# A change to a kernel

A Trainium2 kernel in Tile. Each change is traced through the code before it is run; then its result is given, and at the end why.

## The inputs

From the reference program:

~~~python
D_MODEL = 1024
BATCH = 1
SEQ = 1024
DEPTH = 2
GRID_W = 64
CTX_LEN = 256
N_ATT_HEADS = 4
ATT_HEAD_DIM = 64
ATT_V_DIM = 2 * ATT_HEAD_DIM
QK_WIDTH = N_ATT_HEADS * 2 * ATT_HEAD_DIM
ATT_WIDTH = N_ATT_HEADS * ATT_V_DIM
CONV_WIDTH = D_MODEL // 4
CONV_WIDTH_K = 3
FOURIER_WIDTH = D_MODEL // 4
FOURIER_GROUPS = 4
FOURIER_GROUP_DIM = FOURIER_WIDTH // FOURIER_GROUPS
MIX_WIDTH = ATT_WIDTH + CONV_WIDTH + FOURIER_WIDTH
IN_WIDTH = 2 * QK_WIDTH + ATT_WIDTH + 3 * CONV_WIDTH + FOURIER_WIDTH
SPLITS = (QK_WIDTH, 2 * QK_WIDTH, 2 * QK_WIDTH + ATT_WIDTH,
          2 * QK_WIDTH + ATT_WIDTH + CONV_WIDTH,
          2 * QK_WIDTH + ATT_WIDTH + 2 * CONV_WIDTH,
          2 * QK_WIDTH + ATT_WIDTH + 3 * CONV_WIDTH)
D_FF = 4 * D_MODEL
Q_BLOCK = 128
ROPE_BASE = 10000.0
LN_EPS = 1e-5
RMS_EPS = 1e-5
DEEPNORM_ALPHA = (2 * DEPTH) ** 0.25
DEEPNORM_BETA = (8 * DEPTH) ** -0.25
kernel_name = "hymba_diffattn_conv_fnet_deepnorm_trunk"
def setup_inputs(seed: int = 0) -> dict:
    key = jax.random.key(seed)
    ks = jax.random.split(key, 20)
    f32 = jnp.float32
    D = D_MODEL
    x = jax.random.normal(ks[0], (BATCH, SEQ, D), f32)
    c = jax.random.normal(ks[1], (BATCH, D), f32)
    ctx = jax.random.normal(ks[2], (BATCH, CTX_LEN, D), f32)
    c_ctx = jax.random.normal(ks[3], (D,), f32)
    w_mod = jax.random.normal(ks[4], (DEPTH, D, 6 * D), f32) * D ** -0.5
    b_mod = jax.random.normal(ks[5], (DEPTH, 6 * D), f32) * 0.02
    col_scale = jnp.ones((IN_WIDTH,), f32).at[2 * QK_WIDTH:2 * QK_WIDTH + ATT_WIDTH].set(DEEPNORM_BETA)
    w_in = jax.random.normal(ks[6], (DEPTH, D, IN_WIDTH), f32) * D ** -0.5 * col_scale
    diff_lambda = jax.random.normal(ks[7], (DEPTH, 4, ATT_HEAD_DIM), f32) * 0.1
    subln_w = 1.0 + 0.02 * jax.random.normal(ks[8], (DEPTH, ATT_V_DIM), f32)
    conv_w = jax.random.normal(ks[9], (DEPTH, CONV_WIDTH_K, CONV_WIDTH), f32) * CONV_WIDTH_K ** -0.5
    conv_b = jax.random.normal(ks[10], (DEPTH, CONV_WIDTH), f32) * 0.02
    w_out = jax.random.normal(ks[11], (DEPTH, MIX_WIDTH, D), f32) * MIX_WIDTH ** -0.5 * DEEPNORM_BETA
    ln1_g = 1.0 + 0.02 * jax.random.normal(ks[12], (DEPTH, D), f32)
    ln1_b = 0.02 * jax.random.normal(ks[13], (DEPTH, D), f32)
    w_up = jax.random.normal(ks[14], (DEPTH, D, D_FF), f32) * D ** -0.5 * DEEPNORM_BETA
    w_down = jax.random.normal(ks[15], (DEPTH, D_FF, D), f32) * D_FF ** -0.5 * DEEPNORM_BETA
    ln2_g = 1.0 + 0.02 * jax.random.normal(ks[16], (DEPTH, D), f32)
    ln2_b = 0.02 * jax.random.normal(ks[17], (DEPTH, D), f32)
    return {"x": x, "c": c, "ctx": ctx, "c_ctx": c_ctx, "w_mod": w_mod, "b_mod": b_mod,
            "w_in": w_in, "diff_lambda": diff_lambda, "subln_w": subln_w, "conv_w": conv_w,
            "conv_b": conv_b, "w_out": w_out, "ln1_g": ln1_g, "ln1_b": ln1_b, "w_up": w_up,
            "w_down": w_down, "ln2_g": ln2_g, "ln2_b": ln2_b}
def setup_inputs(seed=0):
    import zlib
    import numpy as np
    out = dict(_drawn_inputs(seed))
    spreads = {}
    factors = {'b_mod': 2.808, 'diff_lambda': 3.539, 'subln_w': 8.0, 'conv_b': 8.0}
    for name, (base, spread) in spreads.items():
        noise = np.random.default_rng([zlib.crc32(name.encode()), seed]).standard_normal(out[name].shape)
        drawn = base * np.exp(spread * noise) if base else spread * noise
        out[name] = __import__('jax').numpy.asarray(drawn.astype(out[name].dtype))
    for name, factor in factors.items():
        out[name] = (out[name] * factor).astype(out[name].dtype)
    return out
~~~

## The kernel

This version passes the check below. Parts that the changes do not touch are left out, as marked.

~~~python
import math
import numpy as np
import concourse.bacc as bacc
import concourse.bass as bass
import concourse.tile as tile
from concourse import mybir
from concourse.bass_utils import run_bass_kernel_spmd
F32 = mybir.dt.float32
F32R = mybir.dt.float32r
AF = mybir.ActivationFunctionType
ALU = mybir.AluOpType
AX = mybir.AxisListType
PSUM = bass.MemoryType.PSUM
DRAM = bass.MemoryType.DRAM
D = 1024
SEQ = 1024
CTX = 256
TOK = SEQ + CTX
DEPTH = 2
NH = 4
FF = 4096
KT = D // 128
NFF = FF // 128
ALPHA = (2 * DEPTH) ** 0.25
SCALE = 64 ** -0.5
LN_EPS = 1e-5
RMS_EPS = 1e-5
Q0, K0, U0, GB0, GC0, FB0 = 0, 4, 8, 10, 12, 14
REST = [(0, 2), (0, 3), (0, 4), (0, 5), (1, 0), (1, 1), (1, 2), (1, 3), (1, 4), (1, 5)]
NREST0 = 3
ORDER = ["k0 u0 u1 F k2 q0 c0 g0 k1 v0 c1 q1 q2 g1 q3 k3 v1", "k0 q0 v0 F u0 c0 g0 k1 q1 u1 c1 g1 k2 q2 k3 q3 v1"]
WQ = 2
BG = 4
DB = (1, 4, 5, 6, 7, 8)
UO = (0, 1, 1, 2, 3, 4, 4, 5)
UE = (0, 0, 1, 2, 3, 3, 4, 5)
RY = 1
PRE = 4
BGD = 1
PREK = 5
BGS = 3
FT = 0
MIXD = 512
WO = ((4, 0), (4, 1), (6, 0), (6, 1))
MANA = None
LAG = 3
HLOAD = (4, 1)
VLOAD = (2, 0)
SLICES = (3, 5, 8)
SQ = 'scalar'
# ... lines 51 to 106 left out
def chunks(n):
    out = []
    c = 0
    while c < n:
        out.append((c, min(512, n - c)))
        c += 512
    return out
class Prog:
    def __init__(self, nc, tc, a, out, pools):
        self.nc, self.tc, self.a, self.out = nc, tc, a, out
        self.cp, self.sp, self.pp, self.dp = pools
        self.n = 0
        self.wsrc, self.wrdy = [], []
        self.WQ = 2
        self.sq = getattr(nc, SQ)
        self.bg = []
        self.modtail = []
        self.tailp = self.p1
        self.tailq = []
    def nm(self, s):
        self.n += 1
        return f"{s}_{self.n}"
    def s5(self, dt=F32, shape=(128, 1280)):
        return self.sp.tile(list(shape), dt, tag="s5", bufs=self.N5, name=self.nm("a"))
    def s4(self, dt=F32, shape=(128, 1024)):
        return self.sp.tile(list(shape), dt, tag="s4", bufs=self.N4, name=self.nm("b"))
    def sm(self, shape, dt=F32, bufs=4, tag=None):
        tag = tag or "sm" + "x".join(map(str, shape))
        return self.cp.tile(list(shape), dt, tag=tag, bufs=bufs, name=self.nm("c"))
    def cst(self, shape, dt=F32):
        n = self.nm("k")
        return self.cp.tile(list(shape), dt, tag=n, bufs=1, name=n)
    def p3(self):
        t = self.pp.tile([128, 3, 512], F32, tag="p3", bufs=2, name=self.nm("p"))
        return t.rearrange("p a b -> p (a b)")
    def p1(self):
        return self.pp.tile([128, 512], F32, tag="p1", bufs=2, name=self.nm("q"))
    def dr(self, shape, dt=F32):
        n = self.nm("d")
        return self.dp.tile(list(shape), dt, tag=n, bufs=1, name=n)
    def load(self, dst, src):
        if dst.dtype == F32R:
            dst = dst.bitcast(F32)
        self.last_load = self.nc.sync.dma_start(dst, src).ins
    def store(self, dst, src):
        if src.dtype == F32R:
            src = src.bitcast(F32)
        self.sq.dma_start(dst, src)
    def lo(self, out, x, hi, eng=None):
        (eng or self.nc.vector).tensor_tensor(out, x, hi, op=ALU.subtract)
    def mm3(self, out, lh, ll, rh, rl, start, stop):
        mm = self.nc.tensor.matmul
        mm(out, lh, rh, start=start, stop=False)
        mm(out, lh, rl, start=False, stop=False)
        mm(out, ll, rh, start=False, stop=stop)
    def wq_push(self, src, shape, los=None):
        self.wsrc.append((src, shape, los))
    def wq_fill(self, depth):
        while self.wsrc and len(self.wrdy) < depth:
            src, shape, los = self.wsrc.pop(0)
            self.wrdy.append(self.wblock(src, shape, los=los))
    def wget(self):
        self.wq_fill(1)
        return self.wrdy.pop(0)
    def run_bg(self, n):
        while n > 0 and self.bg:
            try:
                n -= next(self.bg[0])
            except StopIteration:
                self.bg.pop(0)
    def flush_bg(self):
        while self.bg:
            self.run_bg(1)
        while self.modtail:
            self.tailq.append(self.modtail.pop(0))
        self.flush_tails()
# ... lines 183 to 202 left out
    def small_loads(self):
        self.ident = self.cst([128, 128])
        self.cw = self.cst([128, 2, 2, 4])
        self.lnc = self.cst([128, 2, 4, KT])
        self.sub = self.cst([128, 2])
        for t, n in ((self.cw, "cw"), (self.lnc, "lnc"), (self.sub, "sub"), (self.ident, "id")):
            self.load(t, self.a[n])
# ... lines 210 to 226 left out
    def mod_jobs(self, idx):
# ... lines 228 to 231 left out
        def job(q, kt):
            cs = slice(256 * q, 256 * q + 256)
            def load():
                w = self.sp.tile([128, 2, 256], F32, tag="mw", bufs=2, name=self.nm("w"))
                with self.tc.issue_after(self.anchor):
                    self.load(w, self.a["wmr"][idx, :, kt:kt + 2, cs])
                return w
            def run(w):
                if kt == 0:
                    acc[q] = {v: self.sp.tile([128, 256], F32, tag="ma", bufs=4, name=self.nm("m")) for v in vecs}
                for v in vecs:
# ... lines 243 to 249 left out
                    if v == 0:
                        yield
                if kt == 4 and self.modtail:
                    self.tailq.append(self.modtail.pop(0))
# ... lines 254 to 261 left out
    def mod_rest(self, idx):
        for load, run in self.mod_jobs(idx):
            for _ in run(load()):
                pass
            self.flush_tails()
            yield 1
    def flush_tails(self):
        while self.tailq:
            for _ in self.tailq.pop(0):
                pass
    def stream(self, jobs):
        w = jobs[0][0]()
        for i, (_, run) in enumerate(jobs):
            nx = jobs[i + 1][0]() if i + 1 < len(jobs) else None
            yield from run(w)
            w = nx
            yield 1
    def mod_tail(self, l, ch, q, acc, rows):
        nc = self.nc
# ... lines 281 to 283 left out
        for v, a in acc.items():
            ps[v] = self.tailp()
            if ch in (2, 5):
                nc.tensor.matmul(ps[v][0:2, 0:256], self.one, a, start=True, stop=True)
            else:
                for i in range(2):
                    nc.tensor.matmul(ps[v][:, 2 * i:2 * i + 2], a[:, 128 * i:128 * i + 128], self.one,
                                     start=True, stop=True)
        yield
        for v in acc:
            if ch in (2, 5):
# ... lines 295 to 303 left out
    def fold(self, l, which, lc, ch, vecs):
        nc = self.nc
        A = self.cst([128, 2, KT])
        B = self.cst([128, 2, KT])
        for v in vecs:
            nc.vector.tensor_tensor(A[:, v], self.lnc[:, lc, which], self.modc[:, l, ch + 1, v], op=ALU.mult)
            nc.vector.tensor_tensor(B[:, v], self.lnc[:, lc, which + 1], self.modc[:, l, ch + 1, v], op=ALU.mult)
            nc.vector.tensor_tensor(B[:, v], B[:, v], self.modc[:, l, ch, v], op=ALU.add)
        return A, B
    def first_xmod(self):
        nc = self.nc
        X, raw, wm, pm, rs = [], {}, {}, {}, {}
        def loads(k):
            if k < KT:
                raw[k] = [self.s4(F32, [128, 4, 256]) for _ in range(2)] + [self.s5()]
                for i in range(2):
                    self.load(raw[k][i], self.a["wm01"][k, :, 4 * i:4 * i + 4])
                self.load(raw[k][2], self.a["xT"][k])
        def conv(k):
            if k < KT:
                wm[k] = []
                for i in range(2):
                    hi, lo = self.s4(F32R, [128, 4, 256]), self.s4(F32R, [128, 4, 256])
                    nc.scalar.copy(hi, raw[k][i])
                    self.lo(lo, raw[k][i], hi)
                    wm[k].append((hi, lo))
        def mod(k):
            ps = pm[k] = self.p1()
            w = wm.pop(k)
            for kt in range(KT):
                for i in range(2):
                    nc.tensor.matmul(ps[0:4, 0:256], self.sHL[:, kt], w[kt // 4][i][:, kt % 4],
                                     start=kt == 0 and i == 0, stop=kt == KT - 1 and i == 1)
            rs[k] = self.sm([4, 256], bufs=4, tag="row")
            nc.scalar.copy(rs[k], ps[0:4, 0:256])
        def fold(k):
            pt = self.p1()
            for i in range(2):
                nc.tensor.matmul(pt[:, 2 * i:2 * i + 2], rs[k][:, 128 * i:128 * i + 128], self.fold4,
                                 start=True, stop=True)
            for i in range(2):
                nc.vector.tensor_scalar(self.modc[:, 0, i, :, k], pt[:, 2 * i:2 * i + 2],
# ... lines 346 to 358 left out
        def part(kt, b):
            for c, w in chunks(TOK):
                self.mm3(ps[b][:, c:c + w], W[b][0][:, kt], W[b][1][:, kt], X[kt][0][:, c:c + w],
                         X[kt][1][:, c:c + w], kt == 0, kt == KT - 1)
# ... lines 363 to 370 left out
        W = []
        for i in range(KT + 2):
# ... lines 373 to 375 left out
            if i == 1:
                W = [self.wget(), self.wget()]
# ... lines 378 to 385 left out
    def wblock(self, src, shape, eng=None, los=None):
        raw = self.s4(F32, shape)
        self.load(raw, src)
        hi = self.s4(F32R, shape)
        lo = (los or self.s4)(F32R, shape)
        self.nc.scalar.copy(hi, raw)
        self.lo(lo, raw, hi, eng)
        return hi, lo
    def proj(self, X, n, bg=0):
        wh, wl = self.wget()
        self.wq_fill(self.WQ)
        ps = self.p3()
        for c, w in chunks(n):
            if bg:
                self.run_bg(1)
            for kt in range(KT):
                xh, xl = X[kt]
                self.mm3(ps[:, c:c + w], wh[:, kt], wl[:, kt], xh[:, c:c + w], xl[:, c:c + w],
                         kt == 0, kt == KT - 1)
        return ps
    def pre(self, X, groups, per, ahead=0):
# ... lines 407 to 409 left out
        for g in groups:
            if g is None:
                yield True
                continue
            c, w = g
            for i in range(2):
                if ps[i] is None:
                    ps[i] = self.p3()
                for kt in range(KT):
# ... lines 419 to 421 left out
                    if kt % per == per - 1:
                        yield False
        self.ready = ps
    def qk(self, ps, n, h, key):
# ... lines 426 to 445 left out
    def vproj(self, X, l, pair):
# ... lines 447 to 449 left out
        for t in range(TOK // 128):
# ... lines 451 to 460 left out
            else:
                nc.vector.tensor_copy(v[:, 1], ps[:, :256])
                self.store(self.Vd[pair][:, t - 1:t + 1], v)
            yield
    def mt_store(self, kt, hi, lo, n):
        g, i = self.MTG[kt]
        self.store(self.MT[g][0][i, :, :n], hi[:, :n])
        self.store(self.MT[g][1][i, :, :n], lo[:, :n])
    def mix_out(self, x, kt, n):
        hi = self.s5(F32R)
        lo = self.s5(F32R)
        self.nc.scalar.copy(hi[:, :n], x[:, :n])
        self.lo(lo[:, :n], x[:, :n], hi[:, :n])
        self.mt_store(kt, hi, lo, n)
    def conv_u(self, X, n):
        z = self.s5()
        ps = self.proj(X, n)
        self.nc.scalar.copy(z[:, :n], ps[:, :n])
        return z
# ... lines 480 to 493 left out
    def conv_gb(self, X, b, n, y):
        ps = self.proj(X, n)
        self.nc.vector.tensor_tensor(y[:, :n], ps[:, :n], y[:, :n], op=ALU.mult)
        self.mix_out(y, 4 + b, n)
    def fourier1(self, PS, n):
# ... lines 499 to 501 left out
        F = []
# ... lines 503 to 506 left out
        for b in range(2):
# ... lines 508 to 511 left out
            R = self.s5(F32, [128, 10, 128])
# ... lines 513 to 576 left out
                                 j == 0, j == 1)
            h, lw = self.s5(F32R), self.s5(F32R)
            for s, e, nn in ((0, SEQ, 8), (SEQ, n, 2)):
                if e > s:
                    pv = po[:, s:e].rearrange("p (r s) -> p r s", r=nn)
                    hv = h[:, s:e].rearrange("p (s r) -> p r s", r=nn)
                    lv = lw[:, s:e].rearrange("p (s r) -> p r s", r=nn)
                    nc.scalar.copy(hv, pv)
                    self.lo(lv, pv, hv)
            self.mt_store(6 + b, h, lw, n)
    def in_proj(self, X, l, PS=None):
        if MANA:
            with self.tc.manual_schedule(engines=MANA):
                self.in_proj_units(X, l, PS)
        else:
            self.in_proj_units(X, l, PS)
    def in_push(self, l):
        wi = self.a["wi"][l]
        units = self.units = ORDER[l].split()
        base = {"f": FB0, "k": K0, "q": Q0, "u": U0, "c": GC0, "g": GB0}
        for u in (["f0", "f1"] if l else []) + units:
            if u == "F":
                continue
            b = int(u[1])
            if u[0] == "v":
                for i in range(2):
                    self.wq_push(self.a["wv"][l, b, :, 4 * i:4 * i + 4], [128, 4, 256])
            else:
                self.wq_push(wi[base[u[0]] + b], [128, KT, 128])
    def in_proj_units(self, X, l, PS):
        n = TOK if l == 0 else SEQ
        self.WQ = WQ
        self.qkd = {}
        self.Vd = [self.dr([128, 10, 256]) for _ in range(2)]
        self.MTG = {4: (0, 0), 5: (0, 1), 6: (0, 2), 7: (0, 3), 0: (1, 0), 1: (1, 1), 2: (1, 2), 3: (2, 0)}
        self.MT = [[self.dr([c, 128, TOK]) for _ in range(2)] for c in (4, 3, 1)]
        self.bg = [self.mod_rest(i) for i in (range(NREST0) if l == 0 else ())]
        if l == 0:
            self.in_push(l)
        units = self.units
        self.wq_fill(2)
        self.fourier1(PS if l == 0 else self.ready, n)
        st = {}
        for u in units:
            if u == units[-2]:
                self.heads = {0: self.head_load(0, l)}
            if u == "F":
                self.fourier2(n)
                continue
            b = int(u[1])
            if u[0] in "kq":
                if u == "k0":
                    self.rc = self.s4()
                    self.load(self.rc, self.a["rc"])
                    self.rs = self.s4()
                    self.load(self.rs, self.a["rs"])
                m = TOK if u[0] == "k" else n
                self.qk(self.proj(X, m), m, b, u[0])
            elif u == "v0":
                for _ in self.vproj(X, l, 0):
                    pass
            elif u[0] == "u":
                st["z", b] = self.conv_u(X, n)
            elif u[0] == "c":
                st["y", b] = self.conv_gc(X, l, b, n, st["z", b])
            elif u[0] == "g":
                self.conv_gb(X, b, n, st["y", b])
            self.run_bg(BG if u != "v0" else 2 * BG)
        self.flush_bg()
        self.v1 = self.vproj(X, l, 1)
    def v_load(self, h):
        v = self.s4(F32, [128, 8, 128]), self.s4(F32, [128, 2, 128])
        c = slice(128 * (h % 2), 128 * (h % 2) + 128)
        self.load(v[0], self.Vd[h // 2][:, :8, c])
        self.load(v[1], self.Vd[h // 2][:, 8:, c])
        return v
    def head_load(self, h, l):
        n = TOK if l == 0 else SEQ
        qh, ql = self.qkd[("q", h)]
        kh, kl = self.qkd[("k", h)]
        Q, K = [], []
        for p in range(2):
            r = slice(64 * p, 64 * p + 64)
            q = self.s5(F32R)
            self.load(q[0:64, :n], qh[r, :n])
            self.load(q[64:128, :n], ql[r, :n])
            k = self.s5(F32R), self.s5(F32R)
            for i in range(2):
                self.load(k[0][64 * i:64 * i + 64], kh[r])
                self.load(k[1][64 * i:64 * i + 64], kl[r])
            Q.append(q)
            K.append(k)
        return Q, K
    def att_S(self, h, qb, keys, p):
        nc = self.nc
        Q, K = self.heads[h]
        k0 = 128 * keys[0]
        nkey = 128 * len(keys)
        qs = slice(128 * qb, 128 * qb + 128)
        ps = self.p3()
        for c, w in chunks(nkey):
            ks = slice(k0 + c, k0 + c + w)
            nc.tensor.matmul(ps[:, c:c + w], Q[p][:, qs], K[p][0][:, ks], start=True, stop=False)
            nc.tensor.matmul(ps[:, c:c + w], Q[p][:, qs], K[p][1][:, ks], start=False, stop=True)
        mx = self.sm([128, 1], bufs=16)
        nc.vector.reduce_max(mx, ps[:, :nkey], axis=AX.X, negate=True)
        return ps, mx
    def att_X(self, ps, mx, nkey, s):
        e = self.s5()
        self.nc.scalar.activation(e[:, :nkey], ps[:, :nkey], AF.Exp, bias=mx, accum_out=s)
        return e
    def att_mix(self, l, nkey, E, S):
        nc = self.nc
        cf = self.sm([128, 1], bufs=16)
        nc.vector.reciprocal(cf, S[1])
        nc.vector.scalar_tensor_tensor(cf, cf, self.nlam[:, l:l + 1], S[0], op0=ALU.mult, op1=ALU.mult)
        w = MIXD if nkey > 256 else 256
        if w:
            nc.vector.scalar_tensor_tensor(E[0][:, :w], E[1][:, :w], cf, E[0][:, :w], op0=ALU.mult, op1=ALU.add)
        if nkey > w:
            r = slice(w, nkey)
            nc.gpsimd.tensor_scalar(E[1][:, r], E[1][:, r], cf, 0.0, op0=ALU.mult, op1=ALU.add)
            nc.gpsimd.tensor_tensor(E[0][:, r], E[1][:, r], E[0][:, r], op=ALU.add)
    def att_T(self, nk, E, aT, b, g):
        nc = self.nc
        w = min(4, nk - 4 * g)
        pt = self.p1().rearrange("p (a q) -> p a q", q=128)
        for i in range(w):
            c = 128 * (4 * g + i)
            nc.tensor.transpose(pt[:, i], E[0][:, c:c + 128], self.ident)
        yield
        bs = slice(128 * b, 128 * b + 128)
        if g == 2:
            nc.vector.tensor_copy(aT[g][:, :w, bs], pt[:, :w])
        else:
            nc.scalar.copy(aT[g][:, :w, bs], pt[:, :w])
    def att_AV(self, h, qb, keys, aT, oT):
        nc = self.nc
        V = self.vh[h]
        nk = len(keys)
        po = self.p1()[:, :256]
        for i, kt in enumerate(keys):
            nc.tensor.matmul(po, V[kt // 8][:, kt % 8], aT[i // 4][:, i % 4], start=i == 0, stop=i == nk - 1)
            if i + 1 in SLICES:
                yield
        yield True
        nc.scalar.copy(oT[:, 128 * qb:128 * qb + 256], po)
    def att_stat(self, n, oT, sums, m, split=False):
        nc = self.nc
        nb = n // 128
        sq = self.s5()
        if split:
            for c, w in chunks(n):
                s = slice(c, c + w)
                if c == 512:
                    nc.scalar.activation(sq[:, s], oT[:, s], AF.Square)
                else:
                    nc.vector.tensor_tensor(sq[:, s], oT[:, s], oT[:, s], op=ALU.mult)
        else:
            nc.gpsimd.tensor_tensor(sq[:, :n], oT[:, :n], oT[:, :n], op=ALU.mult)
        yield
        ps = self.p1()
        for t in range(nb):
            c = slice(128 * t, 128 * t + 128)
            nc.tensor.matmul(ps[:, 2 * t:2 * t + 2], sq[:, c], self.one, start=True, stop=True)
        pv = ps[:, 0:2 * nb].rearrange("p (t two) -> p t two", two=2)[:, :, 0]
        ms = m[:, :nb]
        nc.vector.scalar_tensor_tensor(ms, sums[:, :nb], RMS_EPS, sums[:, :nb], op0=ALU.mult, op1=ALU.mult)
        nc.vector.scalar_tensor_tensor(ms, pv, 1.0 / 128, ms, op0=ALU.mult, op1=ALU.add)
        nc.gpsimd.tensor_tensor(ms, ms, self.mhalf[:, :nb], op=ALU.pow)
        yield
    def att_fin(self, l, h, oT, sums, m):
        nc = self.nc
        n = TOK if l == 0 else SEQ
        nb = n // 128
        yield from self.att_stat(n, oT, sums, m)
        pt = self.p1()
        nc.tensor.transpose(pt[0:nb, 0:128], m[:, :nb], self.ident)
        mr = self.sm([10, 128], bufs=4, tag="row")
        nc.vector.tensor_copy(mr[0:nb], pt[0:nb, 0:128])
        yield
        dm = self.dr([10, 128])
        self.store(dm[0:nb], mr[0:nb])
        mb = self.s5()
        self.load(mb[:, :n], dm.rearrange("a b -> (a b)")[None, :n].to_broadcast([128, n]))
        yield
        nc.gpsimd.tensor_tensor(oT[:, :n], oT[:, :n], mb[:, :n], op=ALU.mult)
        yield
        yield
        hi = self.s5(F32R)
        lo = self.s5(F32R)
        nc.scalar.activation(hi[:, :n], oT[:, :n], AF.Copy, scale=self.sub[:, l:l + 1])
        yield
        nc.vector.scalar_tensor_tensor(lo[:, :n], oT[:, :n], self.sub[:, l:l + 1], hi[:, :n],
                                       op0=ALU.mult, op1=ALU.subtract)
        yield
        self.mt_store(h, hi, lo, n)
    def att_last(self, l, oT, sums, m):
        nc = self.nc
        n = TOK if l == 0 else SEQ
        for _ in self.att_stat(n, oT, sums, m, True):
            pass
        hi, lo = self.last
        for c, w in chunks(n):
            pt = self.p1()
            for i in range(w // 128):
                t = c // 128 + i
                nc.tensor.transpose(pt[:, 128 * i:128 * i + 128], m[:, t:t + 1].to_broadcast([128, 128]),
                                    self.ident)
            cs = slice(c, c + w)
            nc.vector.scalar_tensor_tensor(oT[:, cs], oT[:, cs], self.sub[:, l:l + 1], pt[:, :w],
                                           op0=ALU.mult, op1=ALU.mult)
            nc.scalar.copy(hi[:, cs], oT[:, cs])
            self.lo(lo[:, cs], oT[:, cs], hi[:, cs])
            yield
    def attention(self, l):
        with self.tc.manual_schedule():
            self.attention_steps(l)
    def attention_steps(self, l):
        jobs = []
        for h in range(NH):
            groups = [(2 * j, range(0, 10)) for j in range(4)]
            if l == 0:
                groups.insert(3, (8, range(8, 10)))
            for gi, (qb, keys) in enumerate(groups):
                for b in range(2):
                    jobs.append((h, qb, keys, b, gi == 0 and b == 0, gi == len(groups) - 1 and b == 1))
        st = {}
        tails = []
        self.vh = {}
        def run_tails():
            for f in list(tails):
                try:
                    next(f)
                except StopIteration:
                    tails.remove(f)
        def v1(k):
            for _ in range(k):
                try:
                    next(self.v1)
                except StopIteration:
                    pass
        N = len(jobs)
        avq = []
        v1(2)
        def av():
            if avq and next(avq[0]):
                tails.append(avq.pop(0))
        for i in range(N + LAG + 1):
            T, L = [], []
            k = i - LAG
            if 0 <= k < N:
                kh, kqb, kkeys, kb, _, klast = jobs[k]
                nk = len(kkeys)
                if kb == 0:
                    st["aT", kh, kqb] = [self.s4(F32, [128, 4, 256]) for _ in range((nk + 3) // 4)]
                E = st[k][0]
                T = [self.att_T(nk, E, st["aT", kh, kqb], kb, g) for g in range((nk + 3) // 4)]
            def t(g):
                if g < len(T):
                    next(T[g])
            def c(g):
                if g < len(T):
                    next(T[g], None)
            if i < N:
                h, qb, keys, b, first, last = jobs[i]
                nkey = 128 * len(keys)
                if first:
                    st["h", h] = (self.s5(), self.sm([128, 10], bufs=3, tag="sums"),
                                  self.sm([128, 10], bufs=3, tag="mrow"))
                sums = st["h", h][1]
                S = [sums[:, qb + b:qb + b + 1], self.sm([128, 1], bufs=16)]
            run_tails()
            if i < N:
                a0 = self.att_S(h, qb + b, keys, 0)
            if i == 0:
                v1(4)
            if i == 1:
                v1(4)
                for kt in range(KT):
                    self.wq_push(self.a["wo"][l, kt], [128, D], self.s5)
                self.vh[0] = self.v_load(0)
            t(0)
            av()
            c(0)
            if i < N:
                e0 = self.att_X(*a0, nkey, S[0])
            if 0 < i <= N:
                self.att_mix(l, 128 * len(jobs[i - 1][2]), *st[i - 1])
            if i < N:
                a1 = self.att_S(h, qb + b, keys, 1)
            t(1)
            av()
            t(2)
            c(1)
            if i < N:
                e1 = self.att_X(*a1, nkey, S[1])
                st[i] = (e0, e1), S
            c(2)
            if i < N:
                if h + 1 < NH:
                    if (qb, b) == HLOAD:
                        self.heads[h + 1] = self.head_load(h + 1, l)
                    if (qb, b) == VLOAD:
                        self.vh[h + 1] = self.v_load(h + 1)
                if h == NH - 1 and (qb, b) in WO:
                    self.wq_fill(1 + len(self.wrdy))
            if 0 <= k < N:
                st.pop(k)
                if kb == 1:
                    avq.append(self.att_AV(kh, kqb, kkeys, st.pop(("aT", kh, kqb)), st["h", kh][0]))
                elif kh and kqb == 2:
                    tails.append(self.att_fin(l, kh - 1, *st["h", kh - 1]))
        while avq:
            av()
        self.wq_fill(8)
        self.tails = tails
        self.last = self.s5(F32R), self.s5(F32R)
        self.fin = self.att_last(l, *st["h", NH - 1])
    def stats(self, y):
        nc = self.nc
        st = self.sm([128, 2, 6], bufs=3)
        for i in range(2):
            nc.vector.bn_stats(st[:, i], y[:, 512 * i:512 * i + 512])
        mv = self.sm([128, 2], bufs=4, tag="mv")
        nc.vector.bn_aggr(mv, st)
        r = self.sm([128, 1], bufs=16)
        nc.vector.tensor_scalar(r, mv[:, 1:2], LN_EPS, None, op0=ALU.add)
        nc.gpsimd.tensor_tensor(r, r, self.mhalf[:, 0:1], op=ALU.pow)
        m = self.sm([128, 1], bufs=16)
        nc.vector.scalar_tensor_tensor(m, mv[:, 0:1], -1.0, r, op0=ALU.mult, op1=ALU.mult)
        return r, m, mv[:, 0:1]
    def layernorm(self, y):
        r, m, _ = self.stats(y)
        self.nc.scalar.activation(y, y, AF.Identity, bias=m, scale=r)
    def bcast(self, ap):
        t = self.s4()
        self.load(t, ap.to_broadcast([128, D]))
        return t
    def to_T(self, ys, A, B, v, X, t0):
        nc = self.nc
        w = 128 * len(ys)
        for kp in range(KT // 2):
            pt = self.p1()
            tmp = self.s4(F32, [128, 512])
            for k in range(2):
                kt = 2 * kp + k
                for i, y in enumerate(ys):
                    nc.tensor.transpose(pt[:, w * k + 128 * i:w * k + 128 * i + 128],
                                        y[:, 128 * kt:128 * kt + 128], self.ident)
            for k in range(2):
                kt = 2 * kp + k
                hi, lo = X[kt]
                sl = slice(t0, t0 + w)
                pk = pt[:, w * k:w * k + w]
                tk = tmp[:, w * k:w * k + w]
                nc.scalar.activation(hi[:, sl], pk, AF.Identity, bias=B[:, v, kt:kt + 1],
                                     scale=A[:, v, kt:kt + 1])
                if k:
                    nc.vector.tensor_scalar(tk, pk, A[:, v, kt:kt + 1], B[:, v, kt:kt + 1],
                                            op0=ALU.mult, op1=ALU.add)
                else:
                    nc.scalar.activation(tk, pk, AF.Identity, bias=B[:, v, kt:kt + 1],
                                         scale=A[:, v, kt:kt + 1])
                self.lo(lo[:, sl], tk, hi[:, sl], nc.gpsimd)
            yield
    def out_proj(self, l):
        nc = self.nc
        n = TOK if l == 0 else SEQ
        T = n // 128
        W = [self.wget() for kt in range(KT)]
        A, B = self.fold(l, 0, l, 3, (0, 1) if l == 0 else (0,))
        if l:
            lg = self.bcast(self.a["lnr"][l - 1, 2:3])
            lb = self.bcast(self.a["lnr"][l - 1, 3:4])
            nc.scalar.mul(lg, lg, ALPHA)
            nc.scalar.mul(lb, lb, ALPHA)
        self.yn = {}
        gs = {}
        X2 = []
        ld = {}
        work = []
        def step(k=1):
            for _ in range(k):
                if work:
                    try:
                        next(work[0])
                    except StopIteration:
                        work.pop(0)
                        step()
        def mload(t, parts=((0, 4, 8), (1, 0, 3))):
            sl = slice(128 * t, 128 * t + 128)
            if t not in ld:
                ld[t] = (self.s4(F32R, [128, KT, 128]), self.s4(F32R, [128, KT, 128]), self.p3())
            for g, k0, k1 in parts:
                for i in range(2):
                    self.load(ld[t][i][:, k0:k1], self.MT[g][i][:, :, sl].rearrange("k p t -> p k t"))
        order = (4, 5, 6, 7, 0, 1, 2, 3)
        def mms(t, c, part=3):
            mh, ml, ps = ld[t]
            sl = slice(128 * t, 128 * t + 128)
            for i, kt in enumerate(order):
                if (i < 7 and part & 1) or (i == 7 and part & 2):
                    lh, ll = (mh[:, kt], ml[:, kt]) if i < 7 else (self.last[0][:, sl], self.last[1][:, sl])
                    self.mm3(ps[:, c:c + 512], lh, ll, W[kt][0][:, c:c + 512],
                             W[kt][1][:, c:c + 512], i == 0, i == KT - 1)
        def post(t):
            ps = ld.pop(t)[2]
            v = int(t >= 8)
            if v not in gs:
                gs[v] = self.bcast(self.grow[(l, 2, v)])
            xr = self.s4()
            self.load(xr, self.xres[t])
            y = self.s4()
            nc.vector.tensor_tensor(y, ps[:, :D], gs[v], op=ALU.mult)
            if l:
                nc.gpsimd.tensor_tensor(xr, xr, lg, op=ALU.mult)
                nc.gpsimd.tensor_tensor(xr, xr, lb, op=ALU.add)
                nc.vector.tensor_tensor(y, y, xr, op=ALU.add)
            else:
                nc.vector.scalar_tensor_tensor(y, xr, ALPHA, y, op0=ALU.mult, op1=ALU.add)
            self.layernorm(y)
            self.yn[t] = self.dr([128, D])
            self.store(self.yn[t], y)
            return y
        self.mlp_push(l)
        ys = {}
        for t in range(2):
            mload(t, ((0, 4, 8),))
        for f in self.tails:
            for _ in f:
                pass
        for t in range(2):
            mload(t, ((1, 0, 3),))
        mms(0, 0, 1)
        mms(0, 512, 1)
        next(self.fin)
        mms(1, 0, 1)
        for _ in self.fin:
            pass
        mms(1, 512, 1)
        for t in range(T):
            if t >= 2:
                mload(t)
            if t == T - 1:
                self.wq_fill(1)
            for c in (0, 512):
                mms(t, c, 2 if t < 2 else 3)
                step()
            if t == T - 1:
                self.wq_fill(2)
            ys[t] = post(t)
            if t == 1:
                X2 += [(self.s5(F32R), self.s5(F32R)) for _ in range(KT)]
            if t % 2 == 0 and t >= 2:
                work.append(self.to_T([ys.pop(t - 2), ys.pop(t - 1)], A, B, int(t - 2 >= 8), X2, 128 * (t - 2)))
        last = self.to_T([ys.pop(T - 2), ys.pop(T - 1)], A, B, int(T - 2 >= 8), X2, 128 * (T - 2))
        while work:
            step()
        if l == 0:
            groups = [(0, 512), (512, 512), None, (1024, 256)]
        else:
            groups = [(0, 512), (512, 256), None, (768, 256)]
        k = 0
        for f in self.pre(X2, groups, PRE, 1):
            k += 1
            if f:
                for _ in last:
                    pass
            elif k >= PREK:
                next(last, None)
        return X2
    def resid_jobs(self, l, T):
        nc = self.nc
        self.X2d = {t: self.dr([128, D]) for t in range(T)}
        G = {}
        def job(q, t):
            cs = slice(512 * q, 512 * q + 512)
            def load():
                if q not in G:
                    G[q] = [[self.sp.tile([128, 256], F32, tag="ma", bufs=4, name=self.nm("m")) for _ in range(2)]
                            for _ in range(2)]
                    for i in range(2):
                        c = slice(512 * q + 256 * i, 512 * q + 256 * i + 256)
                        for j in range(2):
                            self.load(G[q][j][i], self.a["lnr"][l, j:j + 1, c].to_broadcast([128, 256]))
                w = self.sp.tile([128, 2, 256], F32, tag="mw", bufs=2, name=self.nm("w"))
                self.load(w.rearrange("p a b -> p (a b)"), self.yn[t][:, cs])
                return w
            def run(w):
                for i in range(2):
                    nc.vector.tensor_tensor(w[:, i], w[:, i], G[q][0][i], op=ALU.mult)
                    nc.vector.tensor_tensor(w[:, i], w[:, i], G[q][1][i], op=ALU.add)
                    if i == 0:
                        yield
                nc.gpsimd.dma_start(self.X2d[t][:, cs], w.rearrange("p a b -> p (a b)"))
                self.nr -= 1
            return load, run
        return [job(q, t) for q in range(2) for t in range(T)]
    def mlp_seq(self, l):
        seq = [("u", 0), ("u", 1), ("u", 2)]
        J = NFF // 2
        for j in range(J - 1 - l):
            seq.append(("d", j))
            seq += [("u", f) for f in (2 * j + 3, 2 * j + 4) if f < NFF]
        if l:
            seq.append(("u", NFF - 1))
        return seq
    def mlp_push(self, l):
        self.WQ = 2
        for k, i in self.mlp_seq(l):
            if k == "u":
                self.wq_push(self.a["wu"][l, i], [128, KT, 128])
            else:
                for e in range(2):
                    self.wq_push(self.a["wd"][l, 2 * i + e], [128, D])
    def mlp(self, X2, l):
        with self.tc.manual_schedule():
            self.mlp_steps(X2, l)
    def wload(self):
        if self.wsrc:
            src, shape, _ = self.wsrc.pop(0)
            raw = self.s4(F32, shape)
            self.load(raw, src)
            self.wraw.append(raw)
    def wconv(self):
        if self.wraw:
            raw = self.wraw.pop(0)
            hi, lo = self.s4(F32R, raw.shape), self.s4(F32R, raw.shape)
            self.nc.scalar.copy(hi, raw)
            self.lo(lo, raw, hi)
            self.wrdy.append((hi, lo))
    def mlp_steps(self, X2, l):
        nc = self.nc
        n = TOK if l == 0 else SEQ
        T = n // 128
        nd = NFF // 2 - 1 - l
        self.acc = []
        self.gs = {}
        self.wraw = []
        self.anchor = self.last_load
        H = {}
        los = []
        jobs = self.resid_jobs(l, T)
        if l == 0:
            for i in range(NREST0, len(REST)):
                jobs += self.mod_jobs(i)
        bg = self.stream(jobs)
        tails = []
        def lo():
            if los:
                los.pop(0)()
        def evac(f, ps, split=False):
            r, hi, lw = self.s5(), self.s5(F32R), self.s5(F32R)
            H[f] = hi, lw
            for c, w in chunks(n) if split else [(0, n)]:
                s = slice(c, c + w)
                nc.scalar.activation(r[:, s], ps[:, s], AF.Relu)
                nc.scalar.activation(hi[:, s], r[:, s], AF.Square)
                nc.gpsimd.tensor_tensor(r[:, s], r[:, s], r[:, s], op=ALU.mult)
                los.append(lambda s=s: self.lo(lw[:, s], r[:, s], hi[:, s]))
        def back(k=1):
            for _ in range(k):
                next(bg, None)
        def tail():
            while self.tailq:
                tails.append(self.tailq.pop(0))
            for f in list(tails):
                if next(f, 0) == 0:
                    tails.remove(f)
        def u(f, tasks, split=False):
            wh, wl = self.wrdy.pop(0)
            ps = self.p3()
            self.tailp = self.p1
            h = 0
            for c, w in chunks(n):
                for k0 in (0, 4):
                    for kt in range(k0, k0 + 4):
                        xh, xl = X2[kt]
                        self.mm3(ps[:, c:c + w], wh[:, kt], wl[:, kt], xh[:, c:c + w], xl[:, c:c + w],
                                 kt == 0, kt == KT - 1)
                    for g in tasks.get(h, ()):
                        g()
                    h += 1
                if split and c + w < n:
                    evac_part(f, ps, c, w)
            while tails:
                tail()
            self.tailp = self.p3
            if split:
                evac_part(f, ps, c, w)
            else:
                evac(f, ps)
        def evac_part(f, ps, c, w):
            if f not in H:
                H[f] = self.s5(F32R), self.s5(F32R), self.s5()
            hi, lw, r = H[f]
            s = slice(c, c + w)
            nc.scalar.activation(r[:, s], ps[:, s], AF.Relu)
            nc.scalar.activation(hi[:, s], r[:, s], AF.Square)
            nc.gpsimd.tensor_tensor(r[:, s], r[:, s], r[:, s], op=ALU.mult)
            los.append(lambda: self.lo(lw[:, s], r[:, s], hi[:, s]))
        def d(j, tasks, post=None):
            W = [self.wrdy.pop(0) for _ in range(2)]
            Hj = [H.pop(2 * j), H.pop(2 * j + 1)]
            for t in range(T):
                sl = slice(128 * t, 128 * t + 128)
                if j == 0:
                    self.acc.append(self.s4())
                for c in (0, 512):
                    ps = self.p1()
                    for i in range(2):
                        self.mm3(ps, Hj[i][0][:, sl], Hj[i][1][:, sl], W[i][0][:, c:c + 512], W[i][1][:, c:c + 512],
                                 i == 0, i == 1)
                    a = self.acc[t][:, c:c + 512]
                    if j == 0:
                        nc.scalar.copy(a, ps)
                    else:
                        nc.vector.tensor_tensor(a, ps, a, op=ALU.add)
                if post:
                    post(t)
                for g in tasks.get(t, ()):
                    g()
            while tails:
                tail()
        xr = {}
        def rload(t):
            if t < T:
                xr[t] = self.s4()
                self.load(xr[t], self.X2d[t])
        def fold_res(t):
            if t < T:
                y = self.acc[t]
                nc.gpsimd.tensor_tensor(y, y, self.gs[int(t >= 8)], op=ALU.mult)
            if t:
                y = self.acc[t - 1]
                nc.vector.scalar_tensor_tensor(y, xr.pop(t - 1), ALPHA, y, op0=ALU.mult, op1=ALU.add)
                rload(t + 1)
        R, S = [], []
        def rawload(f):
            raw = self.s4()
            self.load(raw, self.a["wd"][l, f])
            R.append(raw)
        def rawmul(eng):
            raw = R.pop(0)
            eng.tensor_tensor(raw, raw, self.gs[0], op=ALU.mult)
            S.append(raw)
        self.lastW = []
        def rawconv():
            raw = S.pop(0)
            hi, lw = self.s4(F32R, [128, D]), self.s4(F32R, [128, D])
            nc.scalar.copy(hi, raw)
            self.lo(lw, raw, hi)
            self.lastW.append((hi, lw))
# ... lines 1231 to 1246 left out
        for j in range(nd):
            last = j == nd - 1
            if last:
                self.gs[0] = self.bcast(self.grow[(l, 5, 0)])
                if l == 0:
# ... lines 1252 to 1277 left out
        if l == 0:
# ... lines 1279 to 1282 left out
            u(NFF - 1, {0: [lo, lambda: rawload(NFF - 2), lambda: rawload(NFF - 1)], 1: [lambda: rawmul(p)],
                        2: [lambda: rawmul(p)], 3: [rawconv], 4: [rawconv, lo], 5: [lo]}, True)
            while los:
                lo()
# ... lines 1287 to 1289 left out
        u(NFF - 2, {0: [lo, lambda: rawload(NFF - 2)], 1: [lambda: rawload(NFF - 1)], 2: [lambda: rawmul(v)],
                    3: [lambda: rawmul(v)]})
        u(NFF - 1, {0: [lo, rawconv], 1: [rawconv], 3: [lo]}, True)
        self.finish_last(l, [H[f][:2] for f in range(NFF - 4, NFF)], lo)
    def finish_last(self, l, H, lo):
        nc = self.nc
        T = SEQ // 128
        lg = self.bcast(self.a["lnr"][l, 2:3])
        lb = self.bcast(self.a["lnr"][l, 3:4])
        W = self.lastW
        P = {}
        halves = (slice(0, 512), slice(512, 1024))
        def mm(t, c, r):
            sl = slice(128 * t, 128 * t + 128)
            if (t, c) not in P:
                P[t, c] = self.p1()
            for i in r:
                self.mm3(P[t, c], H[i][0][:, sl], H[i][1][:, sl], W[i][0][:, c:c + 512], W[i][1][:, c:c + 512],
                         i == 0, i == 3)
        def fin1(t):
            r, mv = st.pop(t)
            m = self.sm([128, 1], bufs=16)
            y = self.acc[t]
            nc.vector.scalar_tensor_tensor(m, mv[:, 0:1], -1.0, r, op0=ALU.mult, op1=ALU.mult)
            nc.scalar.activation(y, y, AF.Identity, bias=m, scale=r)
            o[t] = self.s4()
            nc.gpsimd.tensor_tensor(o[t], y, lg, op=ALU.mult)
        def fin2(t):
            nc.vector.tensor_tensor(o[t], o[t], lb, op=ALU.add)
            self.store(self.out[128 * t:128 * t + 128], o.pop(t))
        st, o = {}, {}
        for t in range(T):
            y = self.acc[t]
# ... lines 1323 to 1341 left out
            nc.gpsimd.tensor_tensor(r, r, self.mhalf[:, 0:1], op=ALU.pow)
            st[t] = r, mv
        x = self.s4()
        for c in halves:
# ... lines 1346 to 1349 left out
    def finish(self, l):
        with self.tc.manual_schedule():
            return self.finish_steps(l)
    def finish_steps(self, l):
        nc = self.nc
        T = TOK // 128
        A, B = self.fold(l + 1, 2, l, 0, (0, 1))
        W = {0: self.lastW, 1: []}
        X, F = [], []
        st, raws = {}, []
        self.xres = {}
        self.wraw = []
        def wraw(f):
            raw = self.s4()
            self.load(raw, self.a["wd"][l, f])
            raws.append(raw)
        def wmul(i):
            nc.gpsimd.tensor_tensor(raws[i], raws[i], self.gs[1], op=ALU.mult)
        def wconv():
            raw = raws.pop(0)
            hi, lo = self.s5(F32R, [128, D]), self.s5(F32R, [128, D])
            nc.scalar.copy(hi, raw)
            self.lo(lo, raw, hi, nc.gpsimd)
            W[1].append((hi, lo))
        def fin(t):
            r, mv = st.pop(t)
            m = self.sm([128, 1], bufs=16)
            y = self.acc[t]
            nc.vector.scalar_tensor_tensor(m, mv[:, 0:1], -1.0, r, op0=ALU.mult, op1=ALU.mult)
            nc.scalar.activation(y, y, AF.Identity, bias=m, scale=r)
            if t < 8:
                self.xres[t] = self.dr([128, D])
                self.store(self.xres[t], y)
        def down(t):
# ... lines 1384 to 1386 left out
            for k, c in enumerate((0, 512)):
# ... lines 1388 to 1394 left out
                if k == 0 and t:
                    fin(t - 1)
            mv = self.sm([128, 2], bufs=4, tag="mv")
            nc.vector.bn_aggr(mv, s6)
            r = self.sm([128, 1], bufs=16)
            nc.vector.tensor_scalar(r, mv[:, 1:2], LN_EPS, None, op0=ALU.add)
            nc.gpsimd.tensor_tensor(r, r, self.mhalf[:, 0:1], op=ALU.pow)
            st[t] = r, mv
        def turn(t0, nt, kts, pt):
            v = int(t0 >= 8)
# ... lines 1405 to 1421 left out
        def part(i, kt, c, w):
            wh, wl = F[i]
            self.mm3(ps[i][:, c:c + w], wh[:, kt], wl[:, kt], X[kt][0][:, c:c + w], X[kt][1][:, c:c + w],
                     kt == 0, kt == KT - 1)
# ... lines 1426 to 1428 left out
        for t in range(T):
# ... lines 1430 to 1440 left out
            if t >= 8:
                self.wconv()
        fin(T - 1)
        F += [self.wrdy.pop(0), self.wrdy.pop(0)]
        ps = [self.p3(), self.p3()]
# ... lines 1446 to 1465 left out
def build(nc, a, out, upto=99):
    Prog.N5, Prog.N4 = 25, 20
    with tile.TileContext(nc, schedule_with_timeline_sim=True) as tc:
        with tc.tile_pool(name="cp", bufs=1) as cp, tc.tile_pool(name="sp", bufs=1) as sp, \
             tc.tile_pool(name="pp", bufs=1, space=PSUM) as pp, \
             tc.tile_pool(name="dp", bufs=1, space=DRAM) as dp:
            P = Prog(nc, tc, a, out, (cp, sp, pp, dp))
            with tc.manual_schedule():
                P.setup()
                X, PS = P.first_xmod()
# ... lines 1476 to 1480 left out
            for l in range(DEPTH):
                for f in (lambda: P.in_proj(X, l, PS if l == 0 else None), lambda: P.attention(l), lambda: P.out_proj(l),
# ... lines 1483 to 1488 left out
                    if step % 5 == 4:
                        X = r
                    step += 1
    return P
def kernel(**inputs):
    arr = host_layout(inputs)
    arr.update(const_arrays())
    nc = bacc.Bacc("TRN2", target_bir_lowering=False, num_devices=1, dynamic_dma_scratch_size=1024)
    a = {k: nc.dram_tensor(k, list(v.shape), F32, kind="ExternalInput").ap() for k, v in arr.items()}
    out = nc.dram_tensor("out", [SEQ, D], F32, kind="ExternalOutput").ap()
    build(nc, a, out)
    r = run_bass_kernel_spmd(nc, [arr], core_ids=[0])
    return np.asarray(r.results[0]["out"]).reshape(1, SEQ, D)
~~~

## The check

Each version is built for the chip and then run in the instruction-level simulator with its race detector on. The run must end, and the outputs must be finite and agree with the reference within bounds. A version can fail by a data race, a semaphore race, a deadlock, NaN or inf, wrong values, a read of memory that it has not written, or a refusal by the build. The simulator fills memory that was never written with NaN and refuses most reads of bytes that still belong to an earlier tile. Tile gives a tile its slot at its first write; tiles of one tag take their slots in the order in which the code first writes them, while other ready work may be reordered; a deadlock over slots is found when the kernel is built.

## Change 1, to the kernel above

~~~diff
--- before.py
+++ after.py
@@ -774,8 +774,7 @@
     def att_last(self, l, oT, sums, m):
         nc = self.nc
         n = TOK if l == 0 else SEQ
-        for _ in self.att_stat(n, oT, sums, m, True):
-            pass
+        yield from self.att_stat(n, oT, sums, m, True)
         hi, lo = self.last
         for c, w in chunks(n):
             pt = self.p1()
@@ -889,10 +888,11 @@
                     tails.append(self.att_fin(l, kh - 1, *st["h", kh - 1]))
         while avq:
             av()
+        self.last = self.s5(F32R), self.s5(F32R)
+        self.fin = self.att_last(l, *st["h", NH - 1])
+        next(self.fin)
         self.wq_fill(8)
         self.tails = tails
-        self.last = self.s5(F32R), self.s5(F32R)
-        self.fin = self.att_last(l, *st["h", NH - 1])
     def stats(self, y):
         nc = self.nc
         st = self.sm([128, 2, 6], bufs=3)
@@ -1009,6 +1009,7 @@
         for t in range(2):
             mload(t, ((1, 0, 3),))
         mms(0, 0, 1)
+        next(self.fin)
         mms(0, 512, 1)
         next(self.fin)
         mms(1, 0, 1)
~~~

### Trace

1. The hunks in order.
 - `att_last`: the drained loop over `att_stat` becomes `yield from`, so its two yields now pass outward. It touches `sq` (tag s5), one p1 bank, `sums` and `m`.
 - End of `attention_steps`: `self.last` (two s5 tiles) and `self.fin` move above `self.wq_fill(8)`, and a `next(self.fin)` is added. It touches `sq` and reads the last head's `oT`.
 - `out_proj`: one more `next(self.fin)` between `mms(0, 0, 1)` and `mms(0, 512, 1)`.

2. Resume counts. `att_stat` yields after the squares and again after the `pow`. The first `next` (attention) emits the three square pieces and stops. The second (after `mms(0, 0, 1)`) emits the ones-matmuls and statistics. The third (after `mms(0, 512, 1)`) emits chunk 0 of `att_last`, and `for _ in self.fin` drains the rest. At l=0 chunks are 0, 512 and 1024; at l=1 they are 0 and 512. No step is skipped and no `next` hits an exhausted generator.

3. What the moved squares read. With n=1280 the pieces are (0,512), (512,512) and (1024,256). For `c == 512` the line is `nc.scalar.activation(sq[:, s], oT[:, s], AF.Square)`, which reads `oT[:, 512:1024]`; the other two use the vector engine. Who has written those columns by then?

4. The writer of `oT` is the end of `att_AV`: `yield True`, followed by `nc.scalar.copy(oT[:, 128 * qb:128 * qb + 256], po)`. The copy therefore needs one more resume after the generator has returned True. `av()` does `if avq and next(avq[0]): tails.append(avq.pop(0))`, so at the True the generator moves to `tails` with its copy still not emitted. Only `run_tails()` or the drain in `out_proj` resumes it.

5. Hand run, l=0. Each head has groups qb = 0, 2, 4, 8, 6, each with b=0,1, so N=40 and i runs 0 to 43.
 - k=35 (head 3, qb=4, b=1) is queued at the end of i=38. Its four resumes are two `av()` calls in i=39 and two in i=40; its copy comes from `run_tails` at i=41.
 - k=37 (qb=8, nk=2) is queued at i=40. No value in SLICES is met, so the first `av()` of i=41 returns True, and its copy is emitted at i=42.
 - k=39 (qb=6, nk=10) is queued at the end of i=42. In i=43 `run_tails()` comes first, then two `av()` calls stop after keys 3 and 5. The loop ends.
 - `while avq: av()` resumes it to key 8, then to `yield True`, and moves it to `tails`.

6. No `run_tails()` follows that loop. The next emitted step is the new `next(self.fin)`. At that point `oT[:, 0:768]` and `oT[:, 1024:1280]` have writers in the code, while columns 768 to 1023 have none. The first resume of that writer is in `out_proj`: `for f in self.tails: for _ in f: pass`. In the kernel before the change, `att_last` first ran after that drain.

7. Could Tile still order the read after the copy? Dependencies follow the access history in traced order: the Square is traced first, so the later copy becomes a write after a read and must wait for the Square. The fault is the same on every schedule. At l=1 groups are 0, 2, 4, 6, and the last is again qb=6, so the same columns are missing.

8. What do those bytes hold? `oT` is `self.s5()` and took its slot at its first copy for head 3. Tag s5 has 25 rotating slots, reused since `first_xmod`. Columns 768:1024 of this tile have never been written under this tile, so they still belong to an earlier s5 tile. The simulator refuses such a read, before any finite wrong value could reach the output.

9. Is there a slot deadlock at build that would come first? `sq` now precedes the wo low parts written by `wq_fill(8)`. Long-lived s5 tiles around there are up to eight wo low parts, two `oT`, `sq`, head 2's `mb`, `hi` and `lo`, and later the two of `self.last`: 16 of 25. The six Q/K tiles of head 3 and the E tiles have had their last readers emitted before `sq`. `sq` is freed by the ones-matmuls after `mms(0, 0, 1)`, which need W and head 0–2 data, all emitted earlier. No cycle shows.

10. PSUM: the pending `po` holds one of two p1 banks until its copy, and the drain precedes the ones-matmuls' `self.p1()`. The Square ahead of that copy on ScalarE does not wait for it, so the strict FIFO there does not lock. Operands are unchanged and legal.

11. Weighing: the build should go through. The certain fault is the Square of layer 0 reading `oT[:, 768:1024]` before the copy left in `tails` has written it. Wrong values would be only the consequence if the read were allowed. The forecast is a refused read of memory this tile has not written.

Verdict before the run: it reads memory that it has not written, or goes out of bounds (chance of passing: 3 in 100).

### Result

The version read memory that it had not written, or went out of bounds.

~~~text
RuntimeError: Attempt to read data for sbuf tensor a_853_4723 (id: 594) accessed memory that's potentially conflicting with
  - a_569_3676 (line 130, 
~~~

## Trying a fix

Steps 4 to 8 found it: `a_853_4723`, an s5 name and likely `oT`, is refused over `a_569_3676`, another s5 tile; the message is cut after line 130. One repair is to resume `tails` once before `next(self.fin)`; moving that call back would undo the change.

~~~diff
--- before.py
+++ after.py
@@ -889,4 +889,5 @@
         while avq:
             av()
+        run_tails()
         self.last = self.s5(F32R), self.s5(F32R)
         self.fin = self.att_last(l, *st["h", NH - 1])
~~~

One `run_tails()` emits the copy into columns 768 to 1023 before the squares in both layers, so Tile orders them as read after write. It also advances head 2's `att_fin`: at l=0 its ninth resume stores, at l=1 its seventh writes `hi` before the remaining wo low parts. `out_proj` drains whatever remains. The risk is a slot deadlock in s5 from this new order, but no reader is left waiting on a later slot, so passing is likely. Chance of passing: 88 in 100.

The patched version passed the check.

The run confirms that the refused read is gone and that the new order of first writes builds; the patched version was not run on a chip. The patch cures the fault. It gives up none of the early squares, though one more resume of head 2's `att_fin` now comes before them. Resuming only the last `att_AV` generator after `while avq` would also put the copy ahead of the squares; that was not run.

## Why change 1 failed

The check's text gives the rule: most reads of bytes that still belong to an earlier tile are refused, and the Square's is one of them.

A chip would be harmed (not run): by the code's order, the Square takes an earlier tile's bytes and the head's RMS for those 256 tokens is wrong.

The trace in hindsight. The forecast was right, by the right cause. Steps 4 to 6 decided it, and their resume counts hold. Step 2's "three square pieces" fits layer 0 alone: with n=1024, layer 1 has two.

Step 9 overcounts: "head 2's `mb`, `hi` and `lo`" and "16 of 25". The only reader of `mb` is the fifth resume of `att_fin`, at i=40 in layer 0 and i=34 in layer 1, so `mb` is already done; the sum is at most 15 (14 in layer 0, where head 2's `oT` is done too).

The patched version builds and passes, so the earlier `sq` brings no slot deadlock with `run_tails()` ahead of it.

To carry over. When a reader of a tile is moved earlier among generators, count the resumes of every generator that writes that tile: code after the `yield` at which a generator stands has not been emitted until one more `next`.
